# A change to a kernel

A Trainium2 kernel in raw Bass. Each change is traced through the code before it is run; then its result is given, and at the end why.

## The inputs

From the reference program:

~~~python
D_MODEL = 1024
BATCH = 1
SEQ = 1024
DEPTH = 1
N_MLA_HEADS = 4
MLA_NOPE_DIM = 64
MLA_ROPE_DIM = 32
MLA_QK_DIM = MLA_NOPE_DIM + MLA_ROPE_DIM
MLA_V_DIM = 64
MLA_Q_RANK = 384
MLA_KV_RANK = 256
MLA_WIDTH = N_MLA_HEADS * MLA_V_DIM
N_FOX_HEADS = 4
FOX_HEAD_DIM = 64
FOX_WIDTH = N_FOX_HEADS * FOX_HEAD_DIM
FOX_FORGET_BIAS_INIT = 3.0
S5_GROUPS = 16
S5_GROUP_CH = 16
S5_STATE = 64
S5_WIDTH = S5_GROUPS * S5_GROUP_CH
N_BRANCHES = 3
BRANCH_WIDTH = 256
D_FF = 2816
CONV_WIDTH = 3
Q_BLOCK = 128
ROPE_THETA = 10000.0
NORM_EPS = 1e-6
NEG_INF = -1e30
IN_WIDTHS = (MLA_Q_RANK, MLA_KV_RANK, MLA_ROPE_DIM,
             FOX_WIDTH, FOX_WIDTH, FOX_WIDTH, N_FOX_HEADS,
             S5_WIDTH, N_BRANCHES * D_MODEL)
D_IN = sum(IN_WIDTHS)
kernel_name = "hybrid_mla_fox_s5_gated_trunk"
~~~

The reference program's inputs, by name, type and shape:

~~~text
x: float32 [1, 1024, 1024]
positions: int32 [1, 1024]
attn_norm_g: float32 [1, 1024]
w_in: float32 [1, 1024, 4772]
q_lat_norm_g: float32 [1, 384]
w_uq: float32 [1, 384, 4, 96]
kv_lat_norm_g: float32 [1, 256]
w_ukv: float32 [1, 256, 4, 128]
mla_q_norm_g: float32 [1, 96]
mla_k_norm_g: float32 [1, 96]
fox_q_norm_g: float32 [1, 64]
fox_k_norm_g: float32 [1, 64]
fox_f_bias: float32 [1, 4]
s5_lambda_re: float32 [1, 16, 64]
s5_lambda_im: float32 [1, 16, 64]
s5_b_re: float32 [1, 16, 64, 16]
s5_b_im: float32 [1, 16, 64, 16]
s5_c_re: float32 [1, 16, 16, 64]
s5_c_im: float32 [1, 16, 16, 64]
s5_d: float32 [1, 16, 16]
s5_log_step: float32 [1, 16]
s5_w_glu: float32 [1, 256, 256]
s5_b_glu: float32 [1, 256]
w_branch: float32 [1, 3, 256, 1024]
w_out: float32 [1, 1024, 1024]
ffn_norm_g: float32 [1, 1024]
w_up: float32 [1, 1024, 5632]
ffn_conv_w: float32 [1, 3, 5632]
w_down: float32 [1, 2816, 1024]
~~~

## The kernel

This version passes the check below. Parts that the changes do not touch are left out, as marked.

~~~python
from contextlib import ExitStack
import math
import numpy as np
import concourse.bass as bass
from concourse import mybir
F32 = mybir.dt.float32
F32R = mybir.dt.float32r
BF16 = mybir.dt.bfloat16
I32 = mybir.dt.int32
ALU = mybir.AluOpType
ACT = mybir.ActivationFunctionType
AX = mybir.AxisListType
P = 128
T, D, KD = 1024, 1024, 8
TT = T // P
BANK = 512
Q_RANK, KV_RANK = 384, 256
H, NOPE, ROPE = 4, 64, 32
QK = NOPE + ROPE
VD = 64
FH, FD = 4, 64
# ... lines 22 to 24 left out
FF, CONV = 2816, 3
EPS = 1e-6
NEG = -1e30
C_Q, C_KV, C_KR = 0, Q_RANK, Q_RANK + KV_RANK
# ... lines 29 to 37 left out
        self.sem, self.n = sem, 0
# ... lines 39 to 52 left out
def cols(tensor, off, *dims):
    n = math.prod(dims)
    ap = tensor[:, off:off + n]
    if len(dims) == 1:
        return ap
    names = "abcd"[:len(dims)]
    return ap.rearrange(f"p ({' '.join(names)}) -> p {' '.join(names)}",
                        **{k: v for k, v in zip(names[1:], dims[1:])})
def setup(nc, ctx, ins):
    m = Memory()
    m.nc, m.ctx, m.ins = nc, ctx, ins
    m.sb = lambda name, shape, dt=F32: ctx.enter_context(nc.sbuf_tensor(name, shape, dt))
    m.scope, m.held = ctx.enter_context(ExitStack()), []
    def sem(name):
        m.held.append(m.scope.enter_context(nc.semaphore(name)))
        return m.held[-1]
    m.sem = sem
    m.R = m.sb("split_arena", [P, RW], F32R)
    r_at = nc.sbuf_base - 4 * RW
    m.F = m.sb("plain_arena", [P, FW], F32)
    f_at = nc.sbuf_base - 4 * FW
    def plain_in_r(name, off, n):
        return nc.alloc_sbuf_tensor_at(name, [P, n], F32, offset=r_at + 4 * off)[:]
    def split_in_f(name, off, n):
        return nc.alloc_sbuf_tensor_at(name, [P, n], F32R, offset=f_at + 4 * off)[:]
    m.plain_in_r, m.split_in_f = plain_in_r, split_in_f
    m.ident = m.sb("ident", [P, P])
# ... lines 80 to 85 left out
    m.g_qlat, m.g_kvlat, m.b_glu = m.colv[:, 148:151], m.colv[:, 151:153], m.colv[:, 153:155]
    m.rowg = m.sb("rowg", [P, 2 * QK + 2 * FD + FH])
    m.stat = m.sb("stat", [P, 64])
    m.statb = m.sb("statb", [P, 64])
    m.cidx = m.sb("cidx", [P, P])
    m.ps = ctx.enter_context(nc.psum_tensor("ps", [P, 8, BANK], F32))
    m.h_hi = cols(m.R, 0, KD, T)
    m.h_lo = cols(m.R, KD * T, KD, T)
    m.dve_step, m.pool_step = (Chain(ctx.enter_context(nc.semaphore(n))) for n in ("dve_step", "pool_step"))
# ... lines 95 to 108 left out
def f32(ap):
    return ap.bitcast(F32)
class NormAndTurn:
# ... lines 112 to 114 left out
        self.sq_done, self.ms_done, self.rstd_done, self.scaled, self.turned, self.hi_done, self.done = (
            m.sem(f"{tag}_{n}") for n in ("sq", "ms", "rstd", "scaled", "turned", "hi", "lo"))
        self.ssq, self.rstd, self.expo = m.stat[:, 0:TT], m.stat[:, 8:8 + TT], m.stat[:, 16:16 + TT]
    def square(self, act, i):
        self.m.nc.scalar.activation(self.squares_to(i), self.rows[:, i, :], ACT.Square,
                                    accum_out=self.ssq[:, i:i + 1]).then_inc(self.sq_done, 1)
        act.wait_ge(self.sq_done, i + 1)
    def mean(self, dve, i):
        dve.wait_ge(self.sq_done, i + 1)
        self.m.nc.vector.tensor_scalar(self.ssq[:, i:i + 1], self.ssq[:, i:i + 1], 1.0 / D, EPS, ALU.mult, ALU.add).then_inc(self.ms_done, 1)
    def powers(self, pool):
# ... lines 126 to 128 left out
        for i in range(TT):
            pool.wait_ge(self.ms_done, i + 1)
            m.nc.gpsimd.tensor_tensor(self.rstd[:, i:i + 1], self.ssq[:, i:i + 1], self.expo[:, i:i + 1], ALU.pow).then_inc(self.rstd_done, 1)
    def scale(self, dve, i):
        dve.wait_ge(self.rstd_done, i + 1)
        self.m.nc.vector.tensor_scalar(self.scaled_to[:, i, :], self.rows[:, i, :], self.rstd[:, i:i + 1], None, ALU.mult).then_inc(self.scaled, 1)
    def turn(self, pe, fills):
        for n in fills:
            half, k = divmod(n, KD)
            if k == 0:
                pe.wait_ge(self.scaled, 4 * half + 4)
# ... lines 140 to 145 left out
    def hi(self, act, fills):
        for n in fills:
            half, k = divmod(n, KD)
            act.wait_ge(self.turned, n + 1)
            self.m.nc.scalar.activation(self.m.h_hi[:, k, half * BANK:(half + 1) * BANK], self.m.ps[:, n % 4, :],
                                        ACT.Copy, scale=self.gain[:, k:k + 1]).then_inc(self.hi_done, 1)
    def lo(self, dve, fills):
        for n in fills:
            half, k = divmod(n, KD)
            cut = slice(half * BANK, (half + 1) * BANK)
            dve.wait_ge(self.hi_done, n + 1)
            self.m.nc.vector.scalar_tensor_tensor(out=self.m.h_lo[:, k, cut], in0=self.m.ps[:, n % 4, :], scalar=self.gain[:, k:k + 1],
                                                  in1=f32(self.m.h_hi[:, k, cut]), op0=ALU.mult, op1=ALU.subtract).then_inc(self.done, 1)
def stage_load_norm_project(m):
    nc = m.nc
    vec_in, row_in, vec_turned, vec_done, const = (m.sem(n) for n in ("vec_in", "row_in", "vec_turned", "vec_done", "const"))
# ... lines 162 to 164 left out
    NW = 426
    HALF = KD // 2
    m.lat = cols(m.F, 0, TT, 672)
    m.fqk = cols(m.F, 5376, TT, 512)
    m.fvf = cols(m.F, 5376 + 4096, TT, 260)
    m.u = cols(m.F, 11552, TT, GR * GC)
    raw = [cols(m.F, 13600 + i * HALF * NW, HALF, NW) for i in range(2)]
    W0 = 2 * KD * T
    w_at = (W0 + 2 * KD * NW, W0)
    w_hi = [cols(m.R, at, KD, NW) for at in w_at]
    w_lo = [cols(m.R, at + KD * NW, KD, NW) for at in w_at]
# ... lines 176 to 181 stand in the diff
            return [(m.lat[:, t, 0:426], 0, 426)]
        if c == 1:
            return [(m.lat[:, t, 426:672], 0, 246), (m.fqk[:, t, 0:180], 246, 180)]
        if c == 2:
            return [(m.fqk[:, t, 180:512], 0, 332), (m.fvf[:, t, 0:92], 332, 92)]
        return [(m.fvf[:, t, 92:260], 0, 168), (m.u[:, t, :], 168, 256)]
    nch = len(chunks)
    tiles = nch * TT
    def copied(n):
        return sum(len(pieces(i // TT, i % TT)) for i in range(n % 2, n + 1, 2))
    m.gate_fill = GateFill(m, GATE_PLAN)
    with nc.Block() as block:
        @block.sync
        def _(sp):
            def weights(c, half):
                first, n = chunks[c]
                if c >= 1:
                    sp.wait_ge(w_lo_done, 2 * (c - 1) + half + 1)
                sp.dma_start(raw[half][:, :, 0:n], w_src[:, HALF * half:HALF * half + HALF, first:first + n]).then_inc(raw_in[half], 16)
            for i in range(4):
                sp.dma_start(nrm.rows[:, i, :], m.ins["x"][0, i * P:(i + 1) * P, :]).then_inc(x_in[i], 16)
            weights(0, 0)
            weights(0, 1)
            for i in range(4, TT):
                sp.dma_start(nrm.rows[:, i, :], m.ins["x"][0, i * P:(i + 1) * P, :]).then_inc(x_in[i], 16)
            at = 0
            for v in (m.ins["mla_q_norm_g"], m.ins["mla_k_norm_g"], m.ins["fox_q_norm_g"], m.ins["fox_k_norm_g"], m.ins["fox_f_bias"]):
                n = v.shape[1]
                sp.dma_start(m.rowg[:, at:at + n], v[0].partition_broadcast(P)).then_inc(row_in, 16)
                at += n
            for c in range(1, nch):
# ... lines 213 to 220 stand in the diff
            sp.dma_start(m.scr_u.rearrange("(t p) c -> p t c", p=P), m.u).then_inc(spill, 16)
            m.gate_fill.load(sp)
        @block.gpsimd
        def _(pool):
            m.pool_step.on(pool)
            m.pool_step(nc.gpsimd.memset(m.ident[:], 0.0))
            m.pool_step(nc.gpsimd.affine_select(out=m.ident[:], in_=m.ident[:], compare_op=ALU.not_equal, fill=1.0,
                                                base=0, pattern=[[-1, P]], channel_multiplier=1))
            m.pool_step(nc.gpsimd.tensor_copy(m.identb[:], m.ident[:]))
            m.pool_step(nc.gpsimd.memset(m.maskb[:], 0.0))
            nc.gpsimd.affine_select(out=m.maskb[:], in_=m.maskb[:], compare_op=ALU.is_ge, fill=NEG,
# ... lines 232 to 237 stand in the diff
            pe.wait_ge(const, 1)
            pe.wait_ge(vec_in, 96)
            for j in range(CONV):
                nc.tensor.transpose(m.ps[:, 5, j * P:j * P + 44], m.vecs[0:44, j * P:(j + 1) * P], m.ident[0:44, 0:44])
            nc.tensor.transpose(m.ps[:, 5, 3 * P:3 * P + 67], m.vecs[0:67, 0:P], m.ident[0:67, 0:67]).then_inc(vec_turned, 1)
            def product(c, t, k, bank):
                width = chunks[c][1]
                hi, lo = (a[:, k, t * P:(t + 1) * P] for a in (m.h_hi, m.h_lo))
                wh, wl = w_hi[c % 2][:, k, 0:width], w_lo[c % 2][:, k, 0:width]
                o = m.ps[:, bank, 0:width]
                nc.tensor.matmul(o, hi, wh, start=(k == 0), stop=False)
                nc.tensor.matmul(o, hi, wl, start=False, stop=False)
                mm = nc.tensor.matmul(o, lo, wh, start=False, stop=(k == KD - 1))
                if k == KD - 1:
                    mm.then_inc(prod, 1)
            nrm.turn(pe, range(4))
            for half in range(2):
                if half:
                    nrm.turn(pe, range(KD + 4, 2 * KD))
                for k in range(KD):
                    pe.wait_ge(nrm.done, half * KD + k + 1)
                    if half == 0:
                        if k % HALF == 0:
                            pe.wait_ge(w_lo_done, k // HALF + 1)
                        if k == 0:
                            pe.wait_ge(vec_done, 2)
                    for j in range(4):
                        t = 4 * half + j
                        if half and k == 0:
                            pe.wait_ge(out_act if t % 2 == 0 else out_dve, copied(t - 4))
# ... lines 268 to 270 left out
            for c in range(1, nch):
                pe.wait_ge(w_lo_done, 2 * c + 2)
                for t in range(TT):
                    n = c * TT + t
                    pe.wait_ge(out_act if n % 2 == 0 else out_dve, copied(n - 4))
                    for k in range(KD):
                        product(c, t, k, 4 + n % 4)
        @block.scalar
        def _(act):
            cw = m.ins["ffn_conv_w"][0]
            act.dma_start(m.vecs[0:44, :].rearrange("f (j c) -> f j c", j=CONV),
                         cw.rearrange("j (f c) -> f j c", c=P)).then_inc(vec_in, 16)
            at = 44
            for v in (m.ins["attn_norm_g"], m.ins["ffn_norm_g"], m.ins["q_lat_norm_g"], m.ins["kv_lat_norm_g"], m.ins["s5_b_glu"]):
                n = v.shape[1] // P
                act.dma_start(m.vecs[at:at + n, 0:P], v[0].rearrange("(r c) -> r c", c=P)).then_inc(vec_in, 16)
                at += n
            def split(c, half):
                n = chunks[c][1]
                act.wait_ge(raw_in[half], 16 * (c + 1))
# ... lines 291 to 296 stand in the diff
            act.wait_ge(vec_done, 2)
            nrm.hi(act, range(2))
            split(0, 0)
            nrm.hi(act, range(2, 4))
            split(0, 1)
            nrm.hi(act, range(4, KD))
            for i in range(4, TT):
                act.wait_ge(x_in[i], 16)
                nrm.square(act, i)
            nrm.hi(act, range(KD, KD + 4))
            split(1, 0), split(1, 1)
            for n in range(tiles):
                if n == 4:
                    nrm.hi(act, range(KD + 4, 2 * KD))
                if n % 2 == 0:
# ... lines 312 to 317 stand in the diff
        @block.vector
        def _(dve):
            def split(c, half):
                n = chunks[c][1]
                dve.wait_ge(w_hi_done, 2 * c + half + 1)
                hi = w_hi[c % 2][:, HALF * half:HALF * half + HALF, 0:n]
                nc.vector.tensor_tensor(w_lo[c % 2][:, HALF * half:HALF * half + HALF, 0:n], raw[half][:, :, 0:n], f32(hi),
                                        ALU.subtract).then_inc(w_lo_done, 1)
            def norms(first, last):
                nrm.mean(dve, first)
                for i in range(first, last):
                    if i + 1 < last:
# ... lines 330 to 343 left out
            nrm.lo(dve, range(KD, KD + 4))
            split(1, 0), split(1, 1)
            for n in range(tiles):
                if n == 4:
                    nrm.lo(dve, range(KD + 4, 2 * KD))
                if n % 2 == 1:
# ... lines 350 to 355 stand in the diff
class GateFill:
    PER_HALF = 3 * KD
    def __init__(self, m, plan):
        self.m = m
        self.banks = [banks[i % len(banks)] for units, banks in plan for i in range(2 * units)]
        self.count = len(self.banks) // 2
        at = 2 * KD * T
        self.raw, self.stage = cols(m.F, 17920, KD, P), cols(m.F, 17408, BANK)
        at += 12 * T
        self.w_hi = [cols(m.R, at + 2 * i * T, KD, P) for i in range(2)]
        self.w_lo = [cols(m.R, at + (2 * i + 1) * T, KD, P) for i in range(2)]
        self.w_in, self.hi, self.lo, self.half_mm, self.out, self.stored = (
            m.sem(f"gate_{n}") for n in ("w_in", "hi", "lo", "mm", "out", "stored"))
        self.at = {"pe": 0, "act": 0}
        self.copied = self.split = self.loaded = self.saved = 0
        self.w_src = m.ins["w_in"][0].rearrange("(k p) n -> p k n", p=P)
    def load(self, sp):
        u, self.loaded = self.loaded, self.loaded + 1
        if u < self.count:
# ... lines 375 to 377 left out
            sp.dma_start(self.raw, self.w_src[:, :, C_G + n * D + d * P:C_G + n * D + (d + 1) * P]).then_inc(self.w_in, 16)
    def sync(self, sp, units):
        for _ in range(units):
            u, self.saved = self.saved, self.saved + 1
            self.load(sp)
            for half in range(2):
                sp.wait_ge(self.out, 2 * u + half + 1)
                sp.dma_start(self.m.scr_gate[u][:, half * BANK:(half + 1) * BANK], self.stage).then_inc(self.stored, 16)
    def all_stored(self, eng):
        eng.wait_ge(self.stored, 32 * self.count)
    def tensor(self, pe, n):
        m, nc = self.m, self.m.nc
        for i in range(self.at["pe"], self.at["pe"] + n):
            half, j = divmod(i, self.PER_HALF)
            u, h = divmod(half, 2)
            k, which = divmod(j, 3)
            if j == 0:
                pe.wait_ge(self.lo, u + 1)
                before = [b for b in range(half) if self.banks[b] == self.banks[half]]
                if before:
                    pe.wait_ge(self.out, before[-1] + 1)
            w = (self.w_hi, self.w_hi, self.w_lo)[which][u % 2]
            src = (m.h_hi, m.h_lo, m.h_hi)[which]
            mm = nc.tensor.matmul(m.ps[:, self.banks[half], :], w[:, k, :], src[:, k, h * BANK:(h + 1) * BANK], start=(j == 0), stop=(j == self.PER_HALF - 1))
            if j == self.PER_HALF - 1:
                mm.then_inc(self.half_mm, 1)
        self.at["pe"] += n
# ... lines 405 to 415 left out
    def split_hi(self, act, u):
        if u < self.count:
            act.wait_ge(self.w_in, 16 * (u + 1))
            if u >= 2:
                act.wait_ge(self.half_mm, 2 * (u - 1))
            self.m.nc.scalar.activation(self.w_hi[u % 2], self.raw, ACT.Copy).then_inc(self.hi, 1)
    def copy_made(self, act):
        while (self.copied + 1) * self.PER_HALF <= self.at["act"]:
            self.copy_out(act)
    def copy_out(self, act):
        act.wait_ge(self.half_mm, self.copied + 1)
        if self.copied:
            act.wait_ge(self.stored, 16 * self.copied)
        self.m.nc.scalar.activation(self.stage, self.m.ps[:, self.banks[self.copied], :], ACT.Copy).then_inc(self.out, 1)
        self.copied += 1
    def gpsimd(self, pool, n):
        for u in range(self.split, min(self.split + n, self.count)):
# ... lines 433 to 439 stand in the diff
S5_UNITS = S5_FIRST + S5_SECOND
assert FOX_UNITS + MLA_UNITS + S5_UNITS == 3 * KD
UNIT = 2 * GateFill.PER_HALF
assert sum(ATT_FILL) == UNIT
GATE_PLAN = ((FOX_PREP, (6, 7)), (H, (7,)), (MLA_FIRST + MLA_PREP, (6, 7)), (H, (7,)), (S5_UNITS, (0, 1)))
ATT_STEPS = H * TT
PAIRS = TT // 2
def value_halves(vv, h):
    hi = slice(VD * (h % 2), VD * (h % 2) + VD)
    lo = slice(VD - VD * (h % 2), 2 * VD - VD * (h % 2))
    return vv[h][:, :, hi], vv[h][:, :, lo]
class Attention:
    def __init__(self, m, tag, kd, q_of, k_of, vv, q_t, k_t, p_buf, pt, osum, branch, ready, fill):
        self.m, self.kd, self.q_of, self.k_of, self.vv, self.q_t, self.k_t = m, kd, q_of, k_of, vv, q_t, k_t
        self.p_buf, self.pt, self.osum, self.branch, self.ready, self.fill = p_buf, pt, osum, branch, ready, fill
# ... lines 455 to 458 left out
        self.S = [m.ps[:, 2 * i:2 * i + 2, :].rearrange("p b n -> p (b n)") for i in range(2)]
# ... lines 460 to 469 left out
    def turn(self, pe, f):
# ... lines 471 to 473 left out
        bank = m.ps[:, 4 + f % 2, :]
        if x[0] == "p":
            _, s, a, n = x
            for j in range(n):
                tr = nc.tensor.transpose(bank[:, j * P:(j + 1) * P], self.p_buf[s % 2][:, (a + j) * P:(a + j + 1) * P], m.ident[:])
        else:
            what, h, half = x
            src = self.q_of if what == "q" else self.k_of
            for j in range(4):
                tr = nc.tensor.transpose(bank[0:self.kd, j * P:(j + 1) * P], src(h, 4 * half + j), m.ident[:])
        tr.then_inc(self.turned, 1)
# ... lines 485 to 491 left out
        S = self.S[s % 2]
# ... lines 493 to 498 left out
    def values(self, pe, n):
# ... lines 500 to 505 left out
        first, second = (2 * p) % 3, (2 * p + 1) % 3
        at = (p % 2) * 2 * P
# ... lines 508 to 524 left out
    def tensor(self, pe):
        self.ready(pe)
        for what in "qk":
            for f in self.fills_of(what, 0):
                self.turn(pe, f)
        self.score(pe, 0)
        self.score(pe, 1)
        for s in range(ATT_STEPS):
            h, i = divmod(s, TT)
            last = h + 1 == H
            if i == 7 and not last:
                self.score(pe, s + 1)
            if s + 2 < ATT_STEPS and i != 6:
                self.score(pe, s + 2)
            if not last and i in (5, 6):
                for f in self.fills_of("qk"[i - 5], h + 1):
                    self.turn(pe, f)
            pe.wait_ge(self.normed, s + 1)
            for f in self.fills_of("p", s):
                self.turn(pe, f)
            self.fill.tensor(pe, ATT_FILL[i])
            if s >= 2 and s % 2 == 0:
                self.values(pe, s // 2 - 1)
        self.values(pe, ATT_STEPS // 2 - 1)
# ... lines 549 to 554 left out
        what, h, half = x
# ... lines 556 to 567 left out
        (hi, _), src = self.place(f)
        self.m.nc.scalar.activation(hi, src, ACT.Copy).then_inc(self.hi, 1)
    def exponent(self, act, s):
# ... lines 571 to 577 left out
        self.m.nc.scalar.activation(self.p_buf[b][:, 0:keys], self.S[b][:, 0:keys], ACT.Exp, bias=self.nmax[:, b:b + 1],
                                    accum_out=self.rsum[:, b:b + 1]).then_inc(self.exped, 1)
    def out_rows(self, g):
        h, half = divmod(g, 2)
# ... lines 582 to 585 left out
        h, half, main, other = self.out_rows(g)
# ... lines 587 to 591 left out
        h, half, _, _ = self.out_rows(g)
# ... lines 593 to 626 left out
        V = self.m.nc.vector
# ... lines 628 to 632 left out
        (hi, lo), src = self.place(f)
# ... lines 634 to 636 left out
        h, half, main, _ = self.out_rows(g)
# ... lines 638 to 640 left out
    def out_lo(self, dve, g):
        h, half, _, _ = self.out_rows(g)
        if h % 2:
            k, cut = 2 * self.branch + h // 2, slice(half * BANK, (half + 1) * BANK)
            dve.wait_ge(self.o_hi, 2 * (h // 2) + half + 1)
            self.m.nc.vector.tensor_tensor(self.m.br_lo[:, k, cut], self.osum[half], f32(self.m.br_hi[:, k, cut]), ALU.subtract).then_inc(self.o_lo, 1)
    def vector(self, dve):
# ... lines 648 to 652 left out
        for s in range(ATT_STEPS + 1):
            h, i = divmod(s, TT)
            last = h + 1 >= H
# ... lines 656 to 674 left out
def stage_fox(m):
# ... lines 676 to 680 left out
    sq = cols(m.F, 11552, ndim, FD)
    ssq, rstd, expo = m.stat[:, 0:ndim], m.statb[:, 0:ndim], cols(m.F, 15648, ndim)
# ... lines 683 to 686 left out
    W0 = 2 * KD * T
    q_t = [cols(m.R, W0 + i * T, T) for i in range(2)]
    vv = [cols(m.R, W0 + 4 * T + h * T, TT, 2 * VD) for h in range(H)]
# ... lines 690 to 695 left out
    sq_done, ms_done, rstd_done, const, z_done, e_done, log_done, sum_done, v_hi, prep = (
        m.sem(f"fox_{n}") for n in ("sq", "ms", "rstd", "const", "z", "e", "log", "sum", "v_hi", "prep"))
# ... lines 698 to 701 left out
    fill = m.gate_fill
    att = Attention(m, "fox", KA, lambda h, t: aug[:, t, h, :], lambda h, t: aug[:, t, FH + h, :],
                    vv, q_t, k_t, p_buf, pt, osum, 1, ready, fill)
    with nc.Block() as block:
# ... lines 706 to 741 left out
        def _(dve):
# ... lines 743 to 757 left out
            V.scalar_tensor_tensor(out=z, in0=z, scalar=0.0, in1=acc, op0=ALU.min, op1=ALU.subtract).then_inc(log_done, 1)
            dve.wait_ge(sq_done, 1)
            step(V.tensor_reduce(ssq, sq, AX.X, ALU.add))
            V.tensor_scalar(ssq, ssq, 1.0 / FD, EPS, ALU.mult, ALU.add).then_inc(ms_done, 1)
            for h in range(H):
                dve.wait_ge(v_hi, h + 1)
# ... lines 764 to 775 left out
            dve.wait_ge(rstd_done, 1)
# ... lines 777 to 780 left out
            V.tensor_tensor(aug[:, :, FH:2 * FH, 0:FD], sqv[:, :, FH:2 * FH, :],
                            gk.unsqueeze(1).unsqueeze(1).to_broadcast([P, TT, FH, FD]), ALU.mult).then_inc(prep, 1)
# ... lines 783 to 790 left out
def reduced(nc, step, ang, turns, absang):
    V = nc.vector
    step(V.tensor_scalar(turns, ang, 1.0 / TWO_PI, ROUND, ALU.mult, ALU.add))
    step(V.tensor_scalar(turns, turns, ROUND, None, ALU.subtract))
    for part in (PI_A, PI_B, PI_C):
        step(V.scalar_tensor_tensor(out=ang, in0=turns, scalar=-part, in1=ang, op0=ALU.mult, op1=ALU.add))
    step(V.tensor_scalar(ang, ang, PI32, -PI32, ALU.min, ALU.max))
    step(V.scalar_tensor_tensor(out=absang, in0=ang, scalar=-1.0, in1=ang, op0=ALU.mult, op1=ALU.min))
    return V.tensor_scalar(absang, absang, math.pi / 2, None, ALU.add)
# ... lines 800 to 852 stand in the diff
            for i, v in enumerate((m.ins["s5_c_re"], m.ins["s5_c_im"])):
                vj = v[0].rearrange("(j g) h p -> g j h p", g=2)
# ... lines 855 to 924 stand in the diff
            dve.wait_ge(pos_in, 16)
# ... lines 926 to 968 stand in the diff
                step(V.tensor_tensor(tmp[1], x2, sb, ALU.mult))
                step(V.tensor_tensor(x1, x1, cb, ALU.mult))
                step(V.tensor_tensor(x2, x2, cb, ALU.mult))
                step(V.tensor_tensor(x1, x1, tmp[1], ALU.subtract))
                last = V.tensor_tensor(x2, x2, tmp[0], ALU.add)
                step(last) if n == 0 else last.then_inc(prep, 1)
            att.vector(dve)
def stage_s5(m):
    nc = m.nc
    J = GR // 2
# ... lines 979 to 997 left out
    at = [16640]
# ... lines 999 to 1017 left out
    ps = m.ps
# ... lines 1019 to 1021 left out
    fill = m.gate_fill
    with nc.Block() as block:
# ... lines 1024 to 1089 left out
        def _(pe):
            I = m.ident
# ... lines 1092 to 1094 left out
            for i in range(3):
                tr = nc.tensor.transpose(ps[:, 7, i * J:(i + 1) * J], rows[i], I[0:J, 0:J])
# ... lines 1097 to 1101 left out
            for g in range(GR):
                tr = nc.tensor.transpose(ps[:, 2 + g // 4, (g % 4) * P:(g % 4 + 1) * P], u[:, g].rearrange("p s h -> p (s h)"), I[:])
# ... lines 1104 to 1108 left out
            for n in range(2 * J):
                i, j = divmod(n, J)
                tr = nc.tensor.transpose(ps[:, 4 + n // 4, (n % 4) * P:(n % 4 + 1) * P], w[i][:, j].rearrange("p s h -> p (s h)"), I[:])
# ... lines 1112 to 1144 left out
            for f in range(4):
                mt, half = divmod(f, 2)
                for q in range(4):
                    st = 4 * half + q
                    tr = nc.tensor.transpose(ps[:, f, q * P:(q + 1) * P], y[:, st, 8 * mt:8 * mt + 8, :].rearrange("p g h -> p (g h)"), I[:])
# ... lines 1150 to 1159 left out
        def _(dve):
# ... lines 1161 to 1228 left out
            for g2 in range(2):
                r = slice(g2 * ST, (g2 + 1) * ST)
                ins = TS(m_im[r, :, g2], t0[r], -1.0, None, ALU.mult)
# ... lines 1232 to 1267 left out
            for i in range(2):
                flat = (a.rearrange("p j c -> p (j c)") for a in (z[i], rho, z_in[i]))
# ... lines 1270 to 1289 left out
            for f in range(4):
                mt, half = divmod(f, 2)
                cut = slice(half * BANK, (half + 1) * BANK)
# ... lines 1293 to 1304 left out
class UpProjection:
# ... lines 1306 to 1308 left out
    HK = KD // 2
    PAIRS = FF // P
    def __init__(self, m):
        self.m = m
        HK, HT = self.HK, BANK
# ... lines 1314 to 1320 left out
        self.raw = [cols(m.F, 16896, 2, 2, HK, P), cols(m.plain_in_r("up_raw1", 28672, 2 * T), 0, 2, 2, HK, P)]
# ... lines 1322 to 1325 left out
        self.w_in = [m.sem(f"up_in{i}") for i in range(2)]
        self.hi = {j: m.sem(f"up_w{j}_hi") for j in range(1, 8)}
        self.lo = {j: m.sem(f"up_w{j}_lo") for j in range(1, 8)}
        self.mm = {j: m.sem(f"up_p{j}") for j in range(1, 8)}
# ... lines 1330 to 1339 left out
    def load(self, sp, i):
        for g in range(2):
            at = g * FF + i * P
# ... lines 1343 to 1346 left out
    def plain(self, j, i):
        raw = self.raw[i % 2]
# ... lines 1349 to 1382 left out
    def tap(self, j, g, i):
        at = 44 * j + g * self.PAIRS + i
# ... lines 1385 to 1401 left out
    def weight_sums_first(self, dve, i):
        V, raw = self.m.nc.vector, self.raw[i % 2]
# ... lines 1404 to 1407 left out
        V.scalar_tensor_tensor(out=self.s[0], in0=raw[:, 1, 0], scalar=-1.0, in1=raw[:, 1, 1], op0=ALU.mult, op1=ALU.subtract).then_inc(self.s_done[1], 1)
        dve.wait_ge(self.s_done[1], i + 1)
        V.scalar_tensor_tensor(out=self.s[1], in0=self.s[0], scalar=-1.0, in1=raw[:, 0, 0], op0=ALU.mult, op1=ALU.subtract).then_inc(self.s_done[2], 1)
    def weight_sums_second(self, dve, i):
        V, raw = self.m.nc.vector, self.raw[i % 2]
# ... lines 1413 to 1436 left out
        V = self.m.nc.vector
        dve.wait_ge((self.scaled_g, self.scaled_v)[g], i + 1)
        V.scalar_tensor_tensor(out=c[:, 1:], in0=up[:, 0:T - 1], scalar=self.tap(1, g, i), in1=c[:, 1:], op0=ALU.mult, op1=ALU.add).then_inc(self.mid, 1)
        self.mids += 1
        dve.wait_ge(self.mid, self.mids)
        V.scalar_tensor_tensor(out=c[:, 2:], in0=up[:, 0:T - 2], scalar=self.tap(0, g, i), in1=c[:, 2:], op0=ALU.mult,
                               op1=ALU.add).then_inc((self.conv_g, self.conv_v)[g], 1)
# ... lines 1444 to 1449 left out
    def product(self, pe, j, i, parts=range(HK)):
        nc = self.m.nc
        if parts[0] == 0:
            pe.wait_ge(self.lo[j], i + 1)
            if j in (1, 2, 7) and i >= 2:
                pe.wait_ge({1: self.c12, 2: self.c11, 7: self.c21}[j], i - 1)
            if j in (3, 4, 5, 6):
                pe.wait_ge({3: self.u4_out, 4: self.p7_out, 5: self.u2_out, 6: self.p1_out}[j], i + 1)
        o = self.bank(self.SUMS[j], i)
        for k in parts:
            for n, (w, h) in enumerate(((0, 0), (0, 1), (1, 0))):
                mm = nc.tensor.matmul(o, self.w[j][w][:, k, :], self.h[j][k][h], start=(j in self.OPENS and k == 0 and n == 0),
                                      stop=(k == self.HK - 1 and n == 2), skip_group_check=True)
        if parts[-1] == self.HK - 1:
            mm.then_inc(self.mm[j], 1)
class DownProjection:
# ... lines 1466 to 1471 left out
        self.w_raw = [cols(m.F, 16896 + i * BANK, BANK) for i in range(2)]
# ... lines 1473 to 1477 left out
        self.w_in = [m.sem(f"down_w_in{i}") for i in range(2)]
        self.x_in = [m.sem(f"down_x_in{t}") for t in range(TT)]
        self.a_hi, self.a_lo, self.w_hi, self.w_lo, self.mm, self.added, self.saved = (
            m.sem(f"down_{n}") for n in ("a_hi", "a_lo", "w_hi", "w_lo", "mm", "add", "saved"))
    def load(self, sp, s):
        half, f = divmod(s, self.FT)
# ... lines 1484 to 1518 left out
    def step(self, pe, s):
        nc = self.m.nc
        half, f = divmod(s, self.FT)
        pe.wait_ge(self.a_lo, s + 1)
        pe.wait_ge(self.w_lo, s + 1)
        (a_hi, a_lo), (w_hi, w_lo) = self.a[s % 2], self.w[s % 2]
        for t in range(TT):
            b = self.ORDER[t]
            if s == 0:
                last = {4: self.up.c11, 5: self.up.c21, 2: self.up.c12}
                if b in last:
                    pe.wait_ge(last[b], self.FT)
            elif f == 0:
                pe.wait_ge(self.added, t + 1)
            cut = slice(t * P, (t + 1) * P)
            o = self.m.ps[:, b, :]
            nc.tensor.matmul(o, a_hi[:, cut], w_hi, start=(f == 0), stop=False)
            nc.tensor.matmul(o, a_hi[:, cut], w_lo, start=False, stop=False)
            nc.tensor.matmul(o, a_lo[:, cut], w_hi, start=False, stop=(f == self.FT - 1)).then_inc(self.mm, 1)
def stage_combine_out_ffn(m):
    nc, ps = m.nc, m.ps
    NB = 3
# ... lines 1541 to 1546 left out
    raw = [cols(m.F, 10240 + i * 2 * P, 2, P) for i in range(2)]
    part = [cols(m.F, 10752 + i * T, T) for i in range(NB)]
# ... lines 1549 to 1554 left out
    w_hi = [cols(m.R, (KD - 1) * T + 2 * i * 2 * P, 2, P) for i in range(2)]
    w_lo = [cols(m.R, (KD - 1) * T + (2 * i + 1) * 2 * P, 2, P) for i in range(2)]
    w_in = [m.sem(f"branch_w_in{i}") for i in range(2)]
# ... lines 1558 to 1560 left out
        m.sem(f"gates_{n}") for n in ("w_hi", "w_lo", "proj", "sigmoid", "mul", "add", "sum", "merged_hi", "merged_lo"))
    wo_hi_done, wo_lo_done, out_mm, x_add, x_in = (m.sem(f"out_{n}") for n in ("w_hi", "w_lo", "mm", "add", "x_in"))
    branch_src = m.ins["w_branch"][0].rearrange("b (k p) n -> b p k n", p=P)
    gate_src = m.scr_gate.rearrange("(d n) p t -> n p d t", n=NB)
    OUT_BANK = tuple(range(8)) + (0, 1, 2, 3) * 2
# ... lines 1566 to 1568 left out
    HK = UpProjection.HK
    LAST = up.PAIRS - 1
    ssq, rstd, expo = m.stat[:, 0:TT], m.stat[:, 8:8 + TT], m.stat[:, 16:16 + TT]
# ... lines 1572 to 1575 left out
    sq_done, ms_done, rstd_done, scaled, turned_a, hi_a, lo_a, turned_b, b12_out, b22_hi, b22_lo, set_read = (
        m.sem(f"ffnn_{n}") for n in ("sq", "ms", "rstd", "scaled", "turned_a", "hi_a", "lo_a", "turned_b", "b12", "b22_hi", "b22_lo", "set_read"))
# ... lines 1578 to 2040 left out
~~~

## The check

Each version is built for the chip and then run in the instruction-level simulator with its race detector on. The run must end, and the outputs must be finite and agree with the reference within bounds. A version can fail by a data race, a semaphore race, a deadlock, NaN or inf, wrong values, a read of memory that it has not written, or a refusal by the build. The simulator fills memory that was never written with NaN and refuses most reads of bytes that still belong to an earlier tile.

## Change 1, to the kernel above

~~~diff
--- before.py
+++ after.py
@@ -176,6 +176,9 @@
     raw_in = [m.sem(f"pw_in{i}") for i in range(2)]
     w_hi_done, w_lo_done, prod, out_act, out_dve = (m.sem(n) for n in ("pw_hi", "pw_lo", "p_prod", "p_act", "p_dve"))
     spill = m.spill = m.sem("spill")
+    lat_ssq, lat_expo, lat_rstd = m.stat[:, 24:40], m.stat[:, 40:56], m.statb[:, 0:2 * TT]
+    lat_parts = ((0, Q_RANK), (Q_RANK, Q_RANK + KV_RANK))
+    lat_sq, lat_ms, lat_rstd_done, lat_normed = (m.sem(f"p_lat_{n}") for n in ("sq", "ms", "rstd", "normed"))
     w_src = m.ins["w_in"][0].rearrange("(k p) n -> p k n", p=P)
     def pieces(c, t):
         if c == 0:
@@ -213,8 +216,7 @@
                 weights(c, 0)
                 weights(c, 1)
             m.gate_fill.load(sp)
-            sp.wait_ge(out_act, copied(2 * TT - 2))
-            sp.wait_ge(out_dve, copied(2 * TT - 1))
+            sp.wait_ge(lat_normed, 2 * TT)
             sp.dma_start(m.scr_lat, m.lat.rearrange("p a b -> p (a b)")).then_inc(spill, 16)
             sp.wait_ge(out_act, copied(tiles - 2))
             sp.wait_ge(out_dve, copied(tiles - 1))
@@ -232,6 +234,9 @@
                                     base=0, pattern=[[-1, P]], channel_multiplier=1).then_inc(const, 1)
             pool.wait_ge(const, 1)
             nrm.powers(pool)
+            m.pool_step(nc.gpsimd.memset(lat_expo, -0.5))
+            pool.wait_ge(lat_ms, 2 * TT)
+            nc.gpsimd.tensor_tensor(lat_rstd, lat_ssq, lat_expo, ALU.pow).then_inc(lat_rstd_done, 1)
             m.gate_fill.gpsimd(pool, 1)
         @block.tensor
         def _(pe):
@@ -291,6 +296,14 @@
                 if c >= 2:
                     act.wait_ge(prod, (c - 1) * TT)
                 nc.scalar.activation(w_hi[c % 2][:, HALF * half:HALF * half + HALF, 0:n], raw[half][:, :, 0:n], ACT.Copy).then_inc(w_hi_done, 1)
+            def lat_squares(t):
+                act.wait_ge((out_act, out_dve)[t % 2], copied(TT + t))
+                for i, (a, b) in enumerate(lat_parts):
+                    n = 2 * t + i
+                    if n:
+                        act.wait_ge(lat_sq, n)
+                    nc.scalar.activation(cols(m.R, 30720, b - a), m.lat[:, t, a:b], ACT.Square,
+                                         accum_out=lat_ssq[:, i * TT + t:i * TT + t + 1]).then_inc(lat_sq, 1)
             for i in range(4):
                 act.wait_ge(x_in[i], 16)
                 nrm.square(act, i)
@@ -312,6 +325,8 @@
                     act.wait_ge(prod, n + 1)
                     for to, first, width in pieces(n // TT, n % TT):
                         nc.scalar.activation(to, m.ps[:, 4 + n % 4, first:first + width], ACT.Copy).then_inc(out_act, 1)
+                if 0 <= n - TT - 2 < TT:
+                    lat_squares(n - TT - 2)
                 if n % TT == TT - 1 and n // TT + 2 < nch:
                     split(n // TT + 2, 0), split(n // TT + 2, 1)
             m.gate_fill.split_hi(act, 0)
@@ -350,6 +365,17 @@
                     dve.wait_ge(prod, n + 1)
                     for to, first, width in pieces(n // TT, n % TT):
                         nc.vector.tensor_copy(to, m.ps[:, 4 + n % 4, first:first + width]).then_inc(out_dve, 1)
+                if n == 2 * TT + 3:
+                    dve.wait_ge(lat_sq, 2 * TT)
+                    for i, (a, b) in enumerate(lat_parts):
+                        part = lat_ssq[:, i * TT:(i + 1) * TT]
+                        nc.vector.tensor_scalar(part, part, 1.0 / (b - a), EPS, ALU.mult, ALU.add).then_inc(lat_ms, TT)
+                if 0 <= n - 2 * TT - 5 < 4:
+                    dve.wait_ge(lat_rstd_done, 1)
+                    for t in range(2 * (n - 2 * TT - 5), 2 * (n - 2 * TT - 5) + 2):
+                        for i, (a, b) in enumerate(lat_parts):
+                            nc.vector.tensor_scalar(m.lat[:, t, a:b], m.lat[:, t, a:b], lat_rstd[:, i * TT + t:i * TT + t + 1], None,
+                                                    ALU.mult).then_inc(lat_normed, 1)
                 if n % TT == TT - 1 and n // TT + 2 < nch:
                     split(n // TT + 2, 0), split(n // TT + 2, 1)
             dve.wait_ge(row_in, 80)
@@ -433,7 +459,7 @@
             pool.wait_ge(self.hi, u + 1)
             self.m.nc.gpsimd.tensor_tensor(self.w_lo[u % 2], self.raw, f32(self.w_hi[u % 2]), ALU.subtract).then_inc(self.lo, 1)
         self.split += n
-FOX_PREP, MLA_FIRST, MLA_PREP, S5_FIRST, S5_SECOND = 4, 2, 5, 3, 2
+FOX_PREP, MLA_FIRST, MLA_PREP, S5_FIRST, S5_SECOND = 4, 1, 6, 3, 2
 ATT_FILL = (9, 8, 7, 6, 6, 5, 4, 3)
 FOX_UNITS = FOX_PREP + H
 MLA_UNITS = MLA_FIRST + MLA_PREP + H
@@ -800,53 +826,62 @@
 def stage_mla(m):
     nc = m.nc
     lat = cols(m.F, 0, TT, 672)
-    lat_t = cols(m.F, 7168, 5, T)
-    w_uq = cols(m.F, 15360, 3, H * QK)
-    w_ukv = [cols(m.F, at, H * 2 * NOPE) for at in (16512, 6608)]
+    W0 = 2 * KD * T
+    block = lambda i: m.R[:, W0 + i * T:W0 + (i + 1) * T]
+    lat_hi = cols(m.split_in_f("mla_lat_hi", 7168, 5 * T), 0, 5, T)
+    lat_lo = [block(i) for i in (0, 4, 5, 6, 1)]
+    w_raw = [cols(m.F, 15360, 3, H * QK)] + [cols(m.F, at, 1, H * 2 * NOPE) for at in (16512, 6608)]
+    w_lo = [cols(m.split_in_f(f"mla_w_lo{i}", at, r * n), 0, r, n) for i, (at, r, n) in enumerate(((15360, 3, H * QK), (16512, 1, 512), (6608, 1, 512)))]
+    w_hi = [cols(m.R, W0 + 10 * T, 3, H * QK)] + [cols(m.R, W0 + at, 1, H * 2 * NOPE) for at in (7 * T, 7 * T + 512)]
     q = cols(m.F, 12288, TT, H, QK)
     kv = cols(m.F, 0, TT, H, 2 * NOPE)
     k = cols(m.F, 7168, TT, H, QK)
-    lsq = cols(m.F, 12288, TT, Q_RANK)
-    sq = cols(m.F, 0, TT * H, QK)
+    sq = cols(m.plain_in_r("mla_sq", W0 + 4 * T, 3 * T), 0, TT * H, QK)
     ang, sin, cos, turns, t1 = (cols(m.F, 5376 + i * 128, TT, ROPE // 2) for i in range(5))
     pos_i, pos8, kr = cols(m.F, 6016, P), cols(m.F, 6144, P), cols(m.F, 6272, TT, ROPE)
     pos_f, inv_freq = cols(m.F, 6528, TT), cols(m.F, 6536, ROPE // 2)
     tmp = [cols(m.F, 15360 + i * 512, TT, H, ROPE // 2) for i in range(2)]
-    W0 = 2 * KD * T
-    q_t = [cols(m.R, W0 + 10 * T + i * T, T) for i in range(2)]
-    vv = [cols(m.R, W0 + at * T, TT, 2 * VD) for at in (1, 7, 4, 5)]
+    q_t = [block(i) for i in (4, 5)]
+    vv = [cols(m.R, W0 + at * T, TT, 2 * VD) for at in (1, 7, 10, 11)]
     k_at = m.split_in_f("mla_kt", 10240, 2 * T)
     k_t = [cols(k_at, i * T, T) for i in range(2)]
     pt = [cols(m.split_in_f(f"mla_pt{i}", i * 3 * T, 3 * T), 0, TT, 3, P) for i in range(2)]
     p_buf = [cols(m.F, 6144, T), cols(m.F, 15360, T)]
     osum = [cols(m.F, 16384 + i * BANK, BANK) for i in range(2)]
-    ssq, rstd, expo = m.stat[:, 0:48], m.statb[:, 0:48], cols(m.F, 6560, 48)
+    expo = cols(m.F, 6560, 32)
+    ssq = [m.stat[:, 32 * i:32 * i + 32] for i in range(2)]
+    rstd = [m.statb[:, 0:32], m.stat[:, 32:64]]
     gq, gk = m.rowg[:, 0:QK], m.rowg[:, QK:2 * QK]
-    lat_in, w_in, pos_in, const, pos_t, sq_done, ms_done, rstd_done, ang_done, rope_done, scaled, filled, copied, q_prod, kv_prod, q_out, kv_out, prep = (
-        m.sem(f"mla_{n}") for n in ("lat_in", "w_in", "pos_in", "const", "pos_t", "sq", "ms", "rstd", "ang", "sincos", "scaled",
-                                    "filled", "copied", "q_prod", "kv_prod", "q_out", "kv_out", "prep"))
+    lat_in, w_in, pos_in, const, pos_t, ms_done, rstd_done, ang_done, rope_done, w_hi_done, w_lo_done, filled, lat_hi_done, lat_lo_done, q_prod, kv_prod, q_out, kv_out, k_out, v_hi, prep = (
+        m.sem(f"mla_{n}") for n in ("lat_in", "w_in", "pos_in", "const", "pos_t", "ms", "rstd", "ang", "sincos", "w_hi", "w_lo",
+                                    "filled", "lat_hi", "lat_lo", "q_prod", "kv_prod", "q_out", "kv_out", "k_out", "v_hi", "prep"))
     pos_t_done = m.sem("mla_pos_t_done")
     def ready(pe):
         pe.wait_ge(prep, 1)
     fill = m.gate_fill
     att = Attention(m, "mlaa", QK, lambda h, t: q[:, t, h, :], lambda h, t: k[:, t, h, :],
                     vv, q_t, k_t, p_buf, pt, osum, 0, ready, fill)
-    v_hi = m.sem("mla_v_hi")
     J = GR // 2
     m.s5_rows = [m.vecs[0:J, 2 * P:3 * P], m.cidx[0:J, :]]
     m.s5_log_step = m.statb[0:J, 60:62]
     m.s5_c = [m.vecs[:, i * P:(i + 1) * P] for i in range(2)]
     m.s5_b = [cols(m.F, 17152 + i * P, J, GC) for i in range(2)]
     m.s5_rows_in, m.s5_c_in, m.s5_b_in = (m.sem(f"s5_{n}_in") for n in ("rows", "c", "b"))
-    with nc.Block() as block:
-        @block.sync
+    def lat_gain(f):
+        r = f // 2
+        return m.g_qlat[:, r:r + 1] if r < 3 else m.g_kvlat[:, r - 3:r - 2]
+    def lat_cut(f):
+        return slice(f % 2 * BANK, (f % 2 + 1) * BANK)
+    with nc.Block() as body:
+        @body.sync
         def _(sp):
             sp.dma_start(pos_i.bitcast(I32)[0:TT, :], m.ins["positions"][0].rearrange("(i p) -> i p", p=P)).then_inc(pos_in, 16)
             sp.wait_ge(m.spill, 32)
             sp.dma_start(lat.rearrange("p a b -> p (a b)"), m.scr_lat).then_inc(lat_in, 16)
-            sp.dma_start(w_uq, m.ins["w_uq"][0].rearrange("(k p) h d -> p k (h d)", p=P)).then_inc(w_in, 16)
+            sp.dma_start(w_raw[0], m.ins["w_uq"][0].rearrange("(k p) h d -> p k (h d)", p=P)).then_inc(w_in, 16)
             for r in range(2):
-                sp.dma_start(w_ukv[r], m.ins["w_ukv"][0, r * P:(r + 1) * P].rearrange("p h d -> p (h d)")).then_inc(w_in, 16)
+                sp.dma_start(w_raw[1 + r][:, 0, :], m.ins["w_ukv"][0, r * P:(r + 1) * P].rearrange("p h d -> p (h d)")).then_inc(w_in, 16)
+            fill.sync(sp, MLA_FIRST)
             for i, v in enumerate((m.ins["s5_lambda_re"], m.ins["s5_lambda_im"])):
                 sp.dma_start(m.s5_rows[i], v[0].rearrange("(j g) p -> j (g p)", g=2)).then_inc(m.s5_rows_in, 16)
             sp.dma_start(m.s5_log_step, m.ins["s5_log_step"][0].rearrange("(j g) -> j g", g=2)).then_inc(m.s5_rows_in, 16)
@@ -855,70 +890,76 @@
                 for g in range(2):
                     for j in range(GR // 2):
                         sp.dma_start(m.s5_c[i][j * GC:(j + 1) * GC, g * ST:(g + 1) * ST], vj[g, j]).then_inc(m.s5_c_in, 16)
-            fill.sync(sp, MLA_UNITS)
-        @block.gpsimd
+            fill.sync(sp, MLA_UNITS - MLA_FIRST)
+        @body.gpsimd
         def _(pool):
             nc.gpsimd.memset(expo, -0.5).then_inc(const, 1)
             for j, f in enumerate(INV_FREQ):
                 nc.gpsimd.memset(inv_freq[:, j:j + 1], f).then_inc(const, 1)
             pool.wait_ge(const, 1 + len(INV_FREQ))
-            fill.gpsimd(pool, 1)
-            for n, (a, b) in enumerate(((0, 16), (16, 48), (16, 48))):
+            fill.gpsimd(pool, 2)
+            for n in range(2):
                 pool.wait_ge(ms_done, n + 1)
-                nc.gpsimd.tensor_tensor(rstd[:, a:b], ssq[:, a:b], expo[:, a:b], ALU.pow).then_inc(rstd_done, 1)
-                fill.gpsimd(pool, (MLA_FIRST, 2, MLA_UNITS - MLA_FIRST - 3)[n])
-        @block.scalar
+                nc.gpsimd.tensor_tensor(rstd[n], ssq[n], expo, ALU.pow).then_inc(rstd_done, 1)
+            fill.gpsimd(pool, MLA_UNITS - 2)
+        @body.scalar
         def _(act):
             fill.scalar(act, MLA_FIRST * UNIT)
-            act.wait_ge(ang_done, 1)
-            nc.scalar.activation(sin, ang, ACT.Sin).then_inc(rope_done, 1)
-            nc.scalar.activation(cos, turns, ACT.Sin).then_inc(rope_done, 1)
             for f in range(10):
                 act.wait_ge(filled, f + 1)
-                r, half = divmod(f, 2)
-                g = m.g_qlat[:, r:r + 1] if r < 3 else m.g_kvlat[:, r - 3:r - 2]
-                nc.scalar.activation(lat_t[:, r, half * BANK:(half + 1) * BANK], m.ps[:, f % 4, :], ACT.Copy, scale=g).then_inc(copied, 1)
+                nc.scalar.activation(lat_hi[:, f // 2, lat_cut(f)], m.ps[:, f % 4, :], ACT.Copy, scale=lat_gain(f)).then_inc(lat_hi_done, 1)
+                if f == 5:
+                    act.wait_ge(w_in, 48)
+                    for hi, raw in zip(w_hi, w_raw):
+                        nc.scalar.activation(hi, raw, ACT.Copy).then_inc(w_hi_done, 1)
             for t in range(TT):
                 act.wait_ge(q_prod, t + 1)
                 nc.scalar.activation(q[:, t].rearrange("p h d -> p (h d)"), m.ps[:, t % 4, 0:H * QK], ACT.Copy).then_inc(q_out, 1)
+                if t == 3:
+                    act.wait_ge(ang_done, 1)
+                    nc.scalar.activation(sin, ang, ACT.Sin).then_inc(rope_done, 1)
+                    nc.scalar.activation(cos, turns, ACT.Sin).then_inc(rope_done, 1)
             act.wait_ge(kv_out, TT)
+            nc.scalar.activation(k[:, :, :, 0:NOPE], kv[:, :, :, 0:NOPE], ACT.Copy).then_inc(k_out, 1)
             for h in range(H):
                 nc.scalar.activation(value_halves(vv, h)[0], kv[:, :, h, NOPE:], ACT.Copy).then_inc(v_hi, 1)
             fill.scalar(act, MLA_PREP * UNIT)
             att.scalar(act)
             fill.copy_made(act)
-        @block.tensor
+        @body.tensor
         def _(pe):
-            fill.tensor(pe, UNIT)
+            fill.tensor(pe, MLA_FIRST * UNIT)
             pe.wait_ge(pos_t, 1)
             nc.tensor.transpose(m.ps[:, 5, 0:TT], pos8[0:TT, :], m.ident[0:TT, 0:TT]).then_inc(pos_t_done, 1)
-            fill.tensor(pe, (MLA_FIRST - 1) * UNIT)
-            pe.wait_ge(scaled, 2)
-            f = 0
-            for r in range(5):
-                for half in range(2):
-                    if f >= 4:
-                        pe.wait_ge(copied, f - 3)
-                    for j in range(4):
-                        tr = nc.tensor.transpose(m.ps[:, f % 4, j * P:(j + 1) * P], lat[:, 4 * half + j, r * P:(r + 1) * P], m.ident[:])
-                    tr.then_inc(filled, 1)
-                    f += 1
-            pe.wait_ge(copied, 10)
-            pe.wait_ge(w_in, 48)
+            pe.wait_ge(lat_in, 16)
+            for f in range(10):
+                r, half = divmod(f, 2)
+                if f >= 4:
+                    pe.wait_ge(lat_lo_done, f - 3)
+                for j in range(4):
+                    tr = nc.tensor.transpose(m.ps[:, f % 4, j * P:(j + 1) * P], lat[:, 4 * half + j, r * P:(r + 1) * P], m.ident[:])
+                tr.then_inc(filled, 1)
+            pe.wait_ge(lat_lo_done, 10)
+            pe.wait_ge(w_lo_done, 3)
+            def product(o, r, w, row, t, first, last):
+                cut = slice(t * P, (t + 1) * P)
+                for n, (x, y) in enumerate(((lat_hi[:, r, cut], w_hi[w]), (lat_hi[:, r, cut], w_lo[w]), (lat_lo[r][:, cut], w_hi[w]))):
+                    mm = nc.tensor.matmul(o, x, y[:, row, :], start=(first and n == 0), stop=(last and n == 2))
+                return mm
             for t in range(TT):
                 if t >= 4:
                     pe.wait_ge(q_out, t - 3)
                 for r in range(3):
-                    mm = nc.tensor.matmul(m.ps[:, t % 4, 0:H * QK], lat_t[:, r, t * P:(t + 1) * P], w_uq[:, r, :], start=(r == 0), stop=(r == 2))
+                    mm = product(m.ps[:, t % 4, 0:H * QK], r, 0, r, t, r == 0, r == 2)
                 mm.then_inc(q_prod, 1)
                 if t >= 2:
                     pe.wait_ge(kv_out, t - 1)
                 for r in range(2):
-                    mm = nc.tensor.matmul(m.ps[:, 4 + t % 2, :], lat_t[:, 3 + r, t * P:(t + 1) * P], w_ukv[r], start=(r == 0), stop=(r == 1))
+                    mm = product(m.ps[:, 4 + t % 2, :], 3 + r, 1 + r, 0, t, r == 0, r == 1)
                 mm.then_inc(kv_prod, 1)
             fill.tensor(pe, MLA_PREP * UNIT)
             att.tensor(pe)
-        @block.vector
+        @body.vector
         def _(dve):
             step = m.dve_step.on(dve)
             V = nc.vector
@@ -926,43 +967,42 @@
             V.tensor_copy(pos8[0:TT, :], pos_i.bitcast(I32)[0:TT, :]).then_inc(pos_t, 1)
             step(V.tensor_scalar(gq, gq, float(QK) ** -0.5, None, ALU.mult))
             dve.wait_ge(lat_in, 16)
-            for n, (a, b) in enumerate(((0, Q_RANK), (Q_RANK, Q_RANK + KV_RANK))):
-                part = lsq[:, :, 0:b - a]
-                step(V.tensor_tensor(part, lat[:, :, a:b], lat[:, :, a:b], ALU.mult))
-                step(V.tensor_reduce(ssq[:, 8 * n:8 * n + 8], part, AX.X, ALU.add))
-                ins = V.tensor_scalar(ssq[:, 8 * n:8 * n + 8], ssq[:, 8 * n:8 * n + 8], 1.0 / (b - a), EPS, ALU.mult, ALU.add)
-                ins.then_inc(ms_done, 1) if n else step(ins)
+            step(V.tensor_copy(kr, lat[:, :, C_KR:C_KR + ROPE]))
+            for f in range(10):
+                dve.wait_ge(lat_hi_done, f + 1)
+                V.scalar_tensor_tensor(out=lat_lo[f // 2][:, lat_cut(f)], in0=m.ps[:, f % 4, :], scalar=lat_gain(f),
+                                       in1=f32(lat_hi[:, f // 2, lat_cut(f)]), op0=ALU.mult, op1=ALU.subtract).then_inc(lat_lo_done, 1)
+                if f == 7:
+                    for i in range(3):
+                        dve.wait_ge(w_hi_done, i + 1)
+                        V.tensor_tensor(w_lo[i], w_raw[i], f32(w_hi[i]), ALU.subtract).then_inc(w_lo_done, 1)
             dve.wait_ge(pos_t_done, 1)
             step(V.tensor_copy(pos_f, m.ps[:, 5, 0:TT]))
             dve.wait_ge(const, 1 + len(INV_FREQ))
             step(V.tensor_copy(t1, pos_f.unsqueeze(2).to_broadcast([P, TT, ROPE // 2])))
             step(V.tensor_tensor(ang, t1, inv_freq.unsqueeze(1).to_broadcast([P, TT, ROPE // 2]), ALU.mult))
             reduced(nc, step, ang, t1, turns).then_inc(ang_done, 1)
-            dve.wait_ge(rstd_done, 1)
-            for n, (a, b) in enumerate(((0, Q_RANK), (Q_RANK, Q_RANK + KV_RANK))):
-                V.tensor_tensor(lat[:, :, a:b], lat[:, :, a:b], rstd[:, 8 * n:8 * n + 8].unsqueeze(2).to_broadcast([P, TT, b - a]),
-                                ALU.mult).then_inc(scaled, 1)
-            step(V.tensor_copy(kr, lat[:, :, C_KR:C_KR + ROPE]))
             for t in range(TT):
                 dve.wait_ge(kv_prod, t + 1)
                 V.tensor_copy(kv[:, t].rearrange("p h d -> p (h d)"), m.ps[:, 4 + t % 2, :]).then_inc(kv_out, 1)
             dve.wait_ge(kv_out, TT)
-            step(V.tensor_copy(k[:, :, :, 0:NOPE], kv[:, :, :, 0:NOPE]))
             step(V.tensor_copy(k[:, :, :, NOPE:QK], kr.unsqueeze(2).to_broadcast([P, TT, H, ROPE])))
+            dve.wait_ge(k_out, 1)
+            dve.wait_ge(q_out, TT)
+            flat = [a.rearrange("p t h d -> p (t h) d") for a in (k, q)]
+            for n in range(2):
+                step(V.tensor_tensor(sq, flat[n], flat[n], ALU.mult))
+                step(V.tensor_reduce(ssq[n], sq, AX.X, ALU.add))
+                V.tensor_scalar(ssq[n], ssq[n], 1.0 / QK, EPS, ALU.mult, ALU.add).then_inc(ms_done, 1)
             for h in range(H):
                 dve.wait_ge(v_hi, h + 1)
                 hi, lo = value_halves(vv, h)
                 step(V.tensor_tensor(lo, kv[:, :, h, NOPE:], f32(hi), ALU.subtract))
-            dve.wait_ge(q_out, TT)
             dve.wait_ge(rope_done, 2)
             for n, (a, g) in enumerate(((k, gk), (q, gq))):
-                flat = a.rearrange("p t h d -> p (t h) d")
-                step(V.tensor_tensor(sq, flat, flat, ALU.mult))
-                step(V.tensor_reduce(ssq[:, 16:48], sq, AX.X, ALU.add))
-                V.tensor_scalar(ssq[:, 16:48], ssq[:, 16:48], 1.0 / QK, EPS, ALU.mult, ALU.add).then_inc(ms_done, 1)
-                dve.wait_ge(rstd_done, 2 + n)
-                step(V.tensor_tensor(sq, flat, rstd[:, 16:48].unsqueeze(2).to_broadcast([P, TT * H, QK]), ALU.mult))
-                step(V.tensor_tensor(flat, sq, g.unsqueeze(1).to_broadcast([P, TT * H, QK]), ALU.mult))
+                dve.wait_ge(rstd_done, n + 1)
+                step(V.tensor_tensor(sq, flat[n], rstd[n].unsqueeze(2).to_broadcast([P, TT * H, QK]), ALU.mult))
+                step(V.tensor_tensor(flat[n], sq, g.unsqueeze(1).to_broadcast([P, TT * H, QK]), ALU.mult))
                 x1, x2 = a[:, :, :, NOPE:NOPE + ROPE // 2], a[:, :, :, NOPE + ROPE // 2:QK]
                 sb, cb = (z.unsqueeze(2).to_broadcast([P, TT, H, ROPE // 2]) for z in (sin, cos))
                 step(V.tensor_tensor(tmp[0], x1, sb, ALU.mult))
~~~

### Trace

1. Hunks in order.
 - Hunk 1 (projection stage): names `lat_ssq` = stat 24:40, `lat_expo` = stat 40:56, `lat_rstd` = statb 0:16, and four semaphores.
 - Hunk 2 (sync): the `scr_lat` spill waits `lat_normed` 16.
 - Hunk 3 (pool): memset of `lat_expo`, wait `lat_ms` 16, one `pow`.
 - Hunks 4 and 5 (scalar): `lat_squares`, scratch at R 30720, called at n = 10..17.
 - Hunk 6 (vector): mean at n = 19, scaling at n = 21..24.
 - Hunk 7: `MLA_FIRST, MLA_PREP` go from 2, 5 to 1, 6.
 - Hunk 8 (`stage_mla` names): hi/lo splits of latents and weights, `sq` in R, new `q_t`, `vv`, `ssq`, `rstd`; SP order changes.
 - Hunk 9 (pool, scalar, tensor bodies): three-term products, no latent `pow`, later `Sin`.
 - Hunk 10 (vector): no latent norm, statistics for k and q in succession; the tail uses banks 0-5 results, `rope_done`, `rstd_done`.

2. Columns of `stat`. `NormAndTurn` uses 0:24, so 24:56 is clear of it, and `lat_rstd` lies in the first 16 of statb's 64. The Square scratch at 30720..31104: the weight buffers start at 16384 and take 4*8*426 = 13632 words, ending at 30016. `GateFill.w_hi[1]` starts at 28672 + 2048 = 30720, but this stage splits only unit 0, into `w_hi[0]` and `w_lo[0]`. No conflict.

3. Does `lat_squares(t)` read finished latents? It waits `(out_act, out_dve)[t % 2]` at `copied(TT + t)`. Tiles t and 8+t have the same parity, so one engine's semaphore covers columns 0:426 and 426:672. For t = 0 the call is at n = 10; for t = 7 at n = 17 it needs DVE's tile 15. DVE's tile 15 needs `prod` 16, and PE has its chunk 1 weights by then. Successive scratch writes are ordered by `act.wait_ge(lat_sq, n)`. Closed.

4. Counts: 16 increments of `lat_sq`, DVE waits 16 at n = 19. Two `tensor_scalar` with `then_inc(lat_ms, TT)` give 8 + 8 = 16, Pool waits 16. Scaling: n = 21, 22, 23, 24 covers t = 0..7, two parts each, 16 increments; the spill waits 16. The rope columns 640:672 in the spill are ordered through `lat_sq`, which followed the copies. An increment of 8 from a compute instruction is odd: the Trainium skill's overview says compute semaphores step by 1. Nothing printed shows a refusal, so a small doubt remains.

5. Unit counts: FOX 8, MLA 1 + 6 + 4 = 11, S5 5, total 24; the assert holds and `GATE_PLAN` is unchanged, since 1 + 6 = 2 + 5. Pool splits 2 + 9 = 11, as before 1 + 2 + 2 + 6 = 11. Could Pool's second split hold back `pow`? Its `hi` may come only from ACT's `fill.scalar(act, MLA_PREP * UNIT)`. ACT reaches that after `q_prod`, `kv_out`, `rope_done` and `v_hi`, none of which needs `rstd_done`. DVE emits both `ms_done` before it waits `v_hi`. No cycle appears in the printed lines; the body of `scalar` is left out.

6. Memory in F: `lat` 0..5376, small tables 5376..6592, `w_raw[2]` 6608..7120, `lat_hi` 7168..12288, `q` 12288..15360, `w_raw[0]` 15360..16512, `w_raw[1]` 16512..17024. These are disjoint. `k` (7168..10240) overlays `lat_hi`: ACT's copy waits `kv_out` 8, which follows `kv_prod` 8, PE's last product. `kv` overlays `lat`: DVE waits `kv_prod`, after all transposes and after `kr` was copied.

7. Memory in R, blocks past W0: `lat_lo` 0, 4, 5, 6, 1; `w_hi` 10, start of 11, and 7; `sq` 4-6; `vv` 1, 7, 10, 11; `q_t` 4, 5. `sq` is written after `k_out` and `q_out` 8, hence after every product. The `vv` hi writes follow `kv_out` 8. `w_lo[i]` is written in place over `w_raw[i]` after `w_hi_done`, so ACT's read is past. The placing of the branch results is left out.

8. Latent turn: `filled` f, ACT writes hi, DVE writes lo from the same bank after `lat_hi_done`, PE reuses bank f % 4 after `lat_lo_done` f - 3. For f = 4 that is 1; for f = 9 it is 6. DVE's pause at f = 7 for `w_hi_done` is fed by ACT after its f = 5. Closed.

9. Banks 4 and 5. PE writes positions with `nc.tensor.transpose(m.ps[:, 5, 0:TT], ...)` and increments `pos_t_done`. DVE reads them by `step(V.tensor_copy(pos_f, m.ps[:, 5, 0:TT]))`. This read now stands after the whole ten-fill loop. The key-value products go to `m.ps[:, 4 + t % 2, :]`, so t = 1 writes bank 5. Is that write held until the read is done?

10. PE's waits before it are `lat_lo_done` 10 and `w_lo_done` 3. On DVE the last of these comes with f = 9, before the read of bank 5. Within the loop `q_out` is waited only from t = 4 and `kv_out` only from t = 2 (`if t >= 2`). At t = 0, PE writes banks 0 and 4; at t = 1, banks 1 and 5, with no wait in between.

11. Could another chain cover it? DVE's later signals are `ang_done` and `kv_out`. `ang_done` is waited by ACT after `q_prod` 4, and PE meets its effect only through `q_out`, from t = 4 on. `kv_out` 1 is waited at t = 2, after bank 5 was written. Nothing reaches PE before t = 1. In the removed code PE had `pe.wait_ge(scaled, 2)`, and DVE issued the scaling after the position copy, and after `ang_done`; that wait supplied the order and is gone.

12. Consequence: a TensorE write of the full bank 5 and a VectorE read of its columns 0:8 are unordered. The PSUM page says of this pairing on one bank and quadrant that the hardware does not arbitrate and raises `PSUM_COLLISION`, so it must be guarded by semaphore. PE's 24 earlier matmuls of t = 0 and t = 1 usually give DVE time, so values may well survive, but time is not an order.

13. The rest of the tail: ACT's `sin` and `cos` wait `ang_done`; `rstd[1]` is `ssq[1]` in place on Pool, and DVE reads it after `rstd_done` 2. The `tmp` writes at 15360 lie over `w_lo[0]`, after all products. These close.

14. Ranking: the missing order on bank 5 exists in every schedule and needs no unseen line. The increment of 8 is a minor doubt, and no deadlock was found. The forecast is a report by the race detector: DVE's read of `m.ps[:, 5, 0:TT]` against PE's t = 1 key-value product.

Verdict before the run: it fails with a data race (chance of passing: 6 in 100).

### Result

The version failed with a data race.

~~~text
PsumBankConflict: PSUM bank conflict (core 0): PE WRITE(ps) and the earlier DVE READ(ps) both use PSUM bank 5, partitions 0-31, and nothing orders them: the earlier instruction is DVE instruction #324 and engine PE is only synchronized with DVE instructions through #323.
Prior Instruction I-5713 : DVE TensorCopy wait:S[mla_pos_t_done]>=1 out=[dt.float32@plain_arena_set+6528:[[18944, 128], [1, 8]]] in=[dt.float32@ps_set+2560:[[4096, 128], [1, 8]]]  update:S[dve_step]++1
Current Instruction I-4303 :  PE Matmult out=[dt.float32@ps_set+2560:[[4096, 128], [1, 512]]] in=[dt.float32r@split_arena_set+23552:[[32768, 128], [1, 512]], dt.float32r@mla_lat_hi_3523_set+3200:[[5120, 128], [1, 128]]] start_tensor_calc=True stop_tensor_calc=False tile_size=(128, 128) tile_position=(0, 0) 
  Fil
~~~

## Trying a fix

Steps 9 to 12 found this fault. DVE instruction #324 is the `pos_f` copy, offset 2560 being bank 5; the PE matmul, with `mla_lat_hi` at 3200, is r = 3, t = 1. PE's known order ends at #323, so the copy must precede signals that PE waits on.

~~~diff
--- before.py
+++ after.py
@@ -969,4 +969,6 @@
             dve.wait_ge(lat_in, 16)
             step(V.tensor_copy(kr, lat[:, :, C_KR:C_KR + ROPE]))
+            dve.wait_ge(pos_t_done, 1)
+            step(V.tensor_copy(pos_f, m.ps[:, 5, 0:TT]))
             for f in range(10):
                 dve.wait_ge(lat_hi_done, f + 1)
@@ -977,6 +979,4 @@
                         dve.wait_ge(w_hi_done, i + 1)
                         V.tensor_tensor(w_lo[i], w_raw[i], f32(w_hi[i]), ALU.subtract).then_inc(w_lo_done, 1)
-            dve.wait_ge(pos_t_done, 1)
-            step(V.tensor_copy(pos_f, m.ps[:, 5, 0:TT]))
             dve.wait_ge(const, 1 + len(INV_FREQ))
             step(V.tensor_copy(t1, pos_f.unsqueeze(2).to_broadcast([P, TT, ROPE // 2])))
~~~

The bank 5 read now precedes all ten `lat_lo_done` increments, and PE waits for ten before any product. PE posts `pos_t_done` before its first latent transpose, so the earlier DVE wait closes no cycle. `pos_f` at 6528:6536 touches neither `lat` nor `kr`, and no count changes. The remaining risk is a second fault hidden by this one, in the new R blocks or in left-out attention lines. Chance of passing: 84 in 100.

The patched version passed the check.

The run confirms that the moved copy closes the bank 5 order and that the check meets no second fault; the patched version was not run on a chip. The patch cures the fault and keeps the change whole. DVE's low-half writes now wait for the position transpose, which PE issues before the latent ones anyway. A PE wait on `ang_done` before the t = 1 key-value product would also order it.

## Why change 1 failed

The Trainium skill's PSUM page gives the rule: accesses by two engines to one bank and quadrant need a semaphore between them. Before the change `pe.wait_ge(scaled, 2)` supplied it, as DVE issued the scaling after the position copy.

A run on a chip could go wrong (not run): an overlap raises `PSUM_COLLISION` and the reader mostly gets wrong data. A PE write that lands first would also replace the positions.

The trace in hindsight. The forecast before the first run was right. Steps 9 to 11 decided it, and step 14 named the exact pair.

Step 11 is false in "PE meets its effect only through `q_out`, from t = 4 on". ACT issues the fourth `q_out` and only then waits `ang_done`. PE's `q_out` waits run from 1 at t = 4 to 4 at t = 7, so none carries that effect. The missing order stands all the more.

Step 12's 24 matmuls recount: 9 + 6 for t = 0, then 9 for t = 1.

The doubt in step 4 about `then_inc(lat_ms, TT)` is settled for this check: the patched version keeps it and passes. Steps 5 and 7 touched left-out lines, the fill's `scalar` body and the branch placing.

To carry over. When a change removes a cross-engine wait or moves a PSUM read later, find which increment, on the read itself or on a later compute instruction or drain of its engine, still reaches the next writer of that bank and quadrant before its first write.
